# A change to a kernel

A Trainium2 kernel in raw Bass. Each change is traced through the code before it is run; then its result is given, and at the end why.

## The inputs

From the reference program:

~~~python
D_MODEL = 2048
BATCH = 1
SEQ = 256
DEPTH = 1
HEAD_DIM = 64
MOBA_HEADS = 16
MOBA_BLOCK = 256
MOBA_TOPK = 3
MOBA_Q_CHUNK = 128
SWA_Q_HEADS = 16
SWA_KV_HEADS = 4
SWA_WINDOW = 128
SWA_BLOCK = 128
N_GROUPS = 4
EXPERTS_PER_GROUP = 8
N_EXPERTS = N_GROUPS * EXPERTS_PER_GROUP
EXPERT_TOP_K = 2
D_EXPERT = D_MODEL // 4
MOE_BLOCK = 128
RMS_EPS = 1e-6
MOBA_W = MOBA_HEADS * HEAD_DIM
SWA_Q_W = SWA_Q_HEADS * HEAD_DIM
SWA_KV_W = SWA_KV_HEADS * HEAD_DIM
IN_SIZES = [MOBA_W, MOBA_W, MOBA_W, SWA_Q_W, SWA_KV_W, SWA_KV_W, D_MODEL, D_MODEL]
IN_COLS = sum(IN_SIZES)
kernel_name = "hybrid_moba_swa_sink_hiermoe_block"
_drawn_inputs = setup_inputs
def setup_inputs(seed: int = 0) -> dict:
    key = jax.random.key(seed)
    ks = jax.random.split(key, 20)
    L, D = DEPTH, D_MODEL
    f32 = jnp.float32
    nrm = lambda k, shape, fan_in: jax.random.normal(k, shape, f32) * fan_in ** -0.5
    gain = lambda k: 1.0 + 0.05 * jax.random.normal(k, (L, D), f32)
    return {
        "x": jax.random.normal(ks[0], (BATCH, SEQ, D), f32),
        "c": jax.random.normal(ks[1], (BATCH, D), f32),
        "w_ada": 0.5 * nrm(ks[2], (L, D, 6 * D), D),
        "b_ada": 0.02 * jax.random.normal(ks[3], (L, 6 * D), f32),
        "g_pre_mix": gain(ks[4]),
        "g_post_mix": gain(ks[5]),
        "w_in": nrm(ks[6], (L, D, IN_COLS), D),
        "swa_sinks": 0.5 * jax.random.normal(ks[7], (L, SWA_Q_HEADS), f32),
        "w_o_moba": nrm(ks[8], (L, MOBA_W, D), MOBA_W),
        "w_o_swa": nrm(ks[9], (L, SWA_Q_W, D), SWA_Q_W),
        "w_out": nrm(ks[10], (L, D, D), D),
        "g_pre_ffn": gain(ks[11]),
        "g_post_ffn": gain(ks[12]),
        "w_router_group": nrm(ks[13], (L, D, N_GROUPS), D),
        "b_router_group": 0.01 * jax.random.normal(ks[14], (L, N_GROUPS), f32),
        "w_router_expert": nrm(ks[15], (L, D, N_EXPERTS), D),
        "b_router_expert": 0.01 * jax.random.normal(ks[16], (L, N_EXPERTS), f32),
        "w_gate": nrm(ks[17], (L, N_EXPERTS, D, D_EXPERT), D),
        "w_up": nrm(ks[18], (L, N_EXPERTS, D, D_EXPERT), D),
        "w_down": nrm(ks[19], (L, N_EXPERTS, D_EXPERT, D), D_EXPERT),
    }
def setup_inputs(seed=0):
    import zlib
    import numpy as np
    out = dict(_drawn_inputs(seed))
    spreads = {}
    factors = {'g_post_ffn': 4.168}
    for name, (base, spread) in spreads.items():
        noise = np.random.default_rng([zlib.crc32(name.encode()), seed]).standard_normal(out[name].shape)
        drawn = base * np.exp(spread * noise) if base else spread * noise
        out[name] = __import__('jax').numpy.asarray(drawn.astype(out[name].dtype))
    for name, factor in factors.items():
        out[name] = (out[name] * factor).astype(out[name].dtype)
    return out
~~~

## The kernel

This version passes the check below. Parts that the changes do not touch are left out, as marked.

~~~python
import concourse.bass as bass
from concourse import mybir
F32 = mybir.dt.float32
F32R = mybir.dt.float32r
I32 = mybir.dt.int32
ALU = mybir.AluOpType
ACT = mybir.ActivationFunctionType
AX = mybir.AxisListType
P = 128
D = 2048
T = 256
TT = T // P
KB = D // P
NB = 512
DB = D // NB
# ... lines 16 to 20 left out
GROUPS, PER_GROUP = 4, 8
E = GROUPS * PER_GROUP
FE = 512
CAP = 64
# ... lines 25 to 33 left out
def decoder_block(nc, x, c, w_ada, b_ada, g_pre_mix, g_post_mix, w_in, swa_sinks, w_o_moba, w_o_swa, w_out,
                  g_pre_ffn, g_post_ffn, w_router_group, b_router_group, w_router_expert, b_router_expert,
                  w_gate, w_up, w_down, out):
    base = 16512
    def place(name, shape, dtype, at):
        return nc.alloc_sbuf_tensor_at(name, shape, dtype, offset=base + at)
    RING, V, XRES, SM = 0, 131072, 186368, 202752
    ring = place("ring", [P, 8, SLOT], F32, RING)
    xres = place("xres", [P, TT, D], F32, XRES)
    U0 = 65536
    hT_hi = place("hT_hi", [P, KB, T], F32R, U0)
    hT_lo = place("hT_lo", [P, KB, T], F32R, U0 + 16384)
    w_hi = place("w_hi", [P, SPLITS, NB], F32R, U0 + 32768)
    w_lo = place("w_lo", [P, SPLITS, NB], F32R, U0 + 40960)
    gates = place("gates", [P, TT, 2 * D], F32, U0 + 49152)
    gateA, gateB = gates[:, :, 0:D], gates[:, :, D:2 * D]
    xn = place("xn", [P, TT, KB, P], F32, U0 + 49152)
    qz = place("qz", [P, 2, 2, T], F32, XRES)
# ... lines 52 to 58 left out
    qk = place("qk", [P, 24, T], F32, V + 16384)
    vA = place("vA", [P, TT, HEADS * HD], F32, V + 40960)
    kB = place("kB", [P, KV, T], F32, V + 49152)
    vB = place("vB", [P, TT, KV * HD], F32, V + 53248)
    xnT = place("xnT", [P, KB, T], F32, V)
    yp = place("yp", [P, TT, KB, P], F32, V + 16384)
    y2 = place("y2", [P, TT, D], F32, V + 16384)
# ... lines 66 to 74 stand in the diff
    ye = place("ye", [P, D], F32, V + 40960)
    pick = place("pick", [P, TT, 2, CAP], F32, V + 49152)
    send = place("send", [P, T], F32, V + 50176)
    act = place("act", [P, 2, T], F32, V + 51200)
    actT = place("actT", [P, 2, 2, P], F32, V + 53248)
    mb = place("mb", [P, NB], F32, SM)
# ... lines 81 to 85 left out
    ident = place("ident", [P, P], F32, SM + 7680)
    msum_flat = place("msum", [P, 6 * KB], F32, SM + 8192)
    msum = msum_flat[:, :].rearrange("p (v k) -> p v k", k=KB)
    badac_flat = place("badac", [P, 6 * KB], F32, SM + 8576)
    badac = badac_flat[:, :].rearrange("p (v k) -> p v k", k=KB)
    gains_flat = place("gains", [P, 4 * KB], F32, SM + 8960)
    gains = gains_flat[:, :].rearrange("p (v k) -> p v k", k=KB)
# ... lines 93 to 98 stand in the diff
    nslope = place("nslope", [P, HEADS + 2], F32, SM + 9824)
    sink = place("sink", [P, HEADS], F32, SM + 9920)
    sel = place("sel", [P, 1], F32, SM + 10048)
    nsink = place("nsink", [P, HEADS], F32, SM + 9984)
    iota = place("iota", [P, T], F32, SM)
    wtok = place("wtok", [P, TT, 36], F32, SM + 1024)
    rank = place("rank", [P, TT, 34], F32, SM + 1312)
    wr = place("wr", [P, KB, 36], F32, SM + 1600)
    rbias = place("rbias", [P, 36], F32, SM + 3904)
    lg = place("lg", [P, TT, 36], F32, SM + 4064)
# ... lines 109 to 116 left out
    slot = place("slot", [P, 36], F32, SM + 5536)
    wsel = place("wsel", [P, 2], F32, SM + 5824)
    desc = place("desc", [P, E], F32, SM + 5696)
    upper = place("upper", [P, P], F32, SM + 6144)
    ones = place("ones", [P, P], F32, SM + 6656)
# ... lines 122 to 127 stand in the diff
    cmpj = place("cmpj", [P, 8, E], F32, V + 40960)
    eidf = place("eidf", [P, 8], F32, SM + 7552)
    bank = [nc.alloc_psum_tensor(f"bank{i}", [P, NB], F32) for i in range(8)]
    mod_rows = nc.dram_tensor("mod_rows", [4, D], F32, kind="Internal").ap()
    ada_v = w_ada[0].rearrange("(p h k) n -> p h k n", p=P, h=2)
# ... lines 133 to 142 left out
    def sem(name):
        return nc.alloc_semaphore(name)
    loaded = [sem(f"slot{s}_loaded") for s in range(8)]
    x_loaded, sink_loaded, rows_loaded, c_loaded, x_again = map(sem, (
        "x_loaded", "sink_loaded", "rows_loaded", "c_loaded", "x_again"))
    rows_T, cols_ready, vecs_T, vecs_rowed = map(sem, ("rows_T", "cols_ready", "vecs_T", "vecs_rowed"))
    c_sig, cond_ready, const_ready = map(sem, ("c_sig", "cond_ready", "const_ready"))
    ssq_done, inv_ready, rstd_ready = map(sem, ("ssq_done", "inv_ready", "rstd_ready"))
    xn_ready, xT_done, xT_evac = map(sem, ("xn_ready", "xT_done", "xT_evac"))
# ... lines 152 to 159 stand in the diff
        "pt_done", "pt_evac", "pv_done", "o_scaled", "ot_done", "ot_evac"))
# ... lines 161 to 168 stand in the diff
    acc_zero, picked, slots_done, slots_evac, got_done, got_evac = map(sem, (
        "acc_zero", "picked", "slots_done", "slots_evac", "got_done", "got_evac"))
    gu_half, sig_done, act_ready, aT_done, aT_evac = map(sem, (
        "gu_half", "sig_done", "act_ready", "aT_done", "aT_evac"))
    y_done, y_evac, send_ready, comb_done, comb_added = map(sem, (
        "y_done", "y_evac", "send_ready", "comb_done", "comb_added"))
    ov_go, ov_pick, ov_got, ov_in, ov_gu, ov_sig, ov_act, ov_aT, ov_aTe, ov_y, ov_ye, ov_comb = (
        sem(f"over_{n}") for n in ("go", "pick", "got", "in", "gu", "sig", "act", "aT", "aTe", "y", "ye", "comb"))
    acc_final, fin_ready, stored = sem("acc_final"), sem("fin_ready"), sem("stored")
# ... lines 178 to 180 left out
    C_GATES, C_O = 50, 82
    U_BLOCKS = 2 * KB
    U_GATES = U_BLOCKS + 7 * KB
    U_IN_END = U_GATES + 8 * KB
# ... lines 185 to 190 stand in the diff
        return ORDER[m % 8], m // 8 + 1
    def front(c):
        return c % 4, 16 * (c // 4 + 1)
    block = nc.Block()
    block.__enter__()
    @block.sync
    def _(sp):
# ... lines 198 to 202 left out
        def cols(v, hf, at):
            return v[:, hf, :, bass.ds(at, NB)]
        sp.dma_start(xres[:, :, :], x_v).then_inc(x_loaded, 16)
        for n in range(C_BLOCKS):
# ... lines 207 to 213 left out
            if part < 4:
                load(n % 4, cols(ada_v, part % 2, (part // 2) * D + q * NB))
            else:
                sp.dma_start(ring[:, n % 4, :].rearrange("p (k n) -> p k n", k=4),
                             in_q[:, q, :, COL_QA:COL_QA + 2 * NB]).then_inc(loaded[n % 4], 16)
        def in_block(n, col, sa, ada_to, split_to, last_split=True):
# ... lines 220 to 233 left out
        for b0, n, col in ((1, 1, COL_KA + NB), (2, 2, COL_QB), (4, 2, COL_VA)):
# ... lines 235 to 256 left out
        for n in range(16):
# ... lines 258 to 260 left out
            else:
                sp.wait_ge(split_ready, U_IN_END + 8 * (n - 3))
# ... lines 263 to 277 left out
        def expert_step(i, first):
            for m in range(24):
# ... lines 280 to 286 left out
                elif m < 6:
                    sp.wait_ge(split_used, U_END + CREDIT)
# ... lines 289 to 305 left out
        for t in range(TT):
            sp.wait_ge(fin_ready, t + 1)
            sp.dma_start(out_t[t], xres[:, t, :]).then_inc(stored, 16)
        sp.wait_ge(stored, 16 * TT)
    @block.gpsimd
    def _(pool):
# ... lines 312 to 332 left out
        pool.dma_start(sink[:, :], swa_sinks[0:1, :].broadcast_to([P, HEADS])).then_inc(sink_loaded, 16)
# ... lines 334 to 348 left out
        pool.dma_start(mod_rows.rearrange("v (k p) -> (v k) p", p=P), vrow[:, :]).then_inc(rows_stored, 16)
        pool.wait_ge(o_scaled, 17)
        pool.wait_ge(ot_evac, 17)
        pool.dma_start(xres[:, :, :], x_v).then_inc(x_again, 16)
        nc.gpsimd.iota(iota[:, :], pattern=[[1, T]], base=0, channel_multiplier=0,
# ... lines 354 to 358 left out
        nc.gpsimd.memset(ones[:, :], 1.0)
        nc.gpsimd.memset(upper[:, :], 1.0)
        pool.drain()
        for t in range(TT):
            nc.gpsimd.iota(wtok[:, t, 34:35], pattern=[[0, 1]], base=t * P, channel_multiplier=1,
                           allow_small_or_imprecise_dtypes=True)
# ... lines 365 to 373 stand in the diff
        for nb in range(DB):
            pool.wait_ge(gated, nb + 1)
            for t in range(TT):
                nc.gpsimd.tensor_tensor(
                    yp[:, t, nb * 4:(nb + 1) * 4, :],
                    gateA[:, t, nb * NB:(nb + 1) * NB].rearrange("p (k q) -> p k q", k=4),
                    gateB[:, t, nb * NB:(nb + 1) * NB].rearrange("p (k q) -> p k q", k=4), ALU.add)\
# ... lines 381 to 389 stand in the diff
    @block.scalar
    def _(sc_e):
        a = nc.scalar
        a_copy = lambda o, i_: a.activation(o, i_, ACT.Copy)
        def squares(n, src, buf):
            for t in range(TT):
                last = a.activation(buf, src[:, t, :], ACT.Square, accum_out=ssq[:, n, t:t + 1])
                sc_e.drain()
            last = sc_e.drain().then_inc(ssq_done, 1)
            sc_e.wait_ge(inv_ready, n + 1)
            a.activation(rstd[:, n, :], inv[:, n, :], ACT.Sqrt).then_inc(rstd_ready, 1)
# ... lines 401 to 408 left out
        squares(0, xres, gateA[:, 0, :])
        def ada_out(m):
            sc_e.wait_ge(ada_half, m * 2 + 2)
            sc_e.wait_ge(col_done, m + 1)
            a_copy(mb[:, :], bank[2][:, :]).then_inc(ada_evac, 1)
        def col_out(m, n):
            sc_e.wait_ge(col_done, m + 2)
            a_copy(msum_flat[:, bass.ds(n * 4, 4)], bank[2][:, 0:4]).then_inc(col_evac, 1)
        sc_e.sem_inc(col_evac, 1)
        for q in range(QUARTERS):
# ... lines 419 to 422 left out
            for k in range(4 * q, 4 * q + 4):
                if k % 4 == 0:
                    sc_e.wait_ge(xT_evac, 8)
                a.activation(xnT[:, k, :], xnT[:, k, :], ACT.Identity, bias=msum[:, 0, k:k + 1],
                             scale=colA[:, k:k + 1]).then_inc(xnT_mod, 1)
        def block_out(u_end, dst, banks=(0, 1), func=ACT.Copy):
            sc_e.wait_ge(split_used, u_end + CREDIT)
# ... lines 430 to 432 left out
        for n in range(2):
            block_out(U_BLOCKS, lambda t: qk[:, 4 * n + 2 * t:4 * n + 2 * t + 2, :].rearrange("p a t -> p (a t)"),
                      banks=((0, 1), (3, 4))[n])
# ... lines 436 to 447 left out
        sc_e.wait_ge(split_used, U_GATES + CREDIT)
# ... lines 449 to 452 left out
        a_copy(vB[:, :, :], bank[1][:, :].rearrange("p (t n) -> p t n", t=TT)).then_inc(block_evac, 1)
# ... lines 454 to 458 left out
        def exps(R, r, i):
# ... lines 460 to 462 left out
            for hh in range(2):
                for t, cut in ((0, t0), (1, t1)):
                    last = a.activation(sc[:, b, hh, cut], sc[:, b, hh, cut], ACT.Exp, scale=0.125,
                                        bias=nm[:, b, hh, t:t + 1], accum_out=den[:, b, hh, t:t + 1])
                if b == 1:
                    head = i * 4 + ((r // 2) * 2 + hh)
                    a.activation(esink[:, b, hh, :], nm[:, b, hh, :], ACT.Exp,
                                        bias=sink[:, bass.ds(head, 1)])
            sc_e.drain().then_inc(exped, 1)
        def pt_out(R, hh):
            sc_e.wait_ge(pt_done, R * 2 + (hh + 3))
            sc_e.wait_ge(pv_done, R * 2 + hh)
            a_copy(pT[:, hh, :], bank[5][:, 0:3 * P]).then_inc(pt_evac, 1)
        def ot_out(R, r, i):
            blk = i * 2 + (r // 2 + (0 if r % 2 == 0 else 16))
            sc_e.wait_ge(ot_done, R + 2)
            a_copy(qk[:, bass.ds(blk, 1), :].rearrange("p a t -> p (a t)"), bank[7][:, 0:T]).then_inc(ot_evac, 1)
        exps(0, 0, 0)
        with sc_e.Fori(0, 4) as i:
            for r in range(4):
# ... lines 483 to 491 left out
                if r % 2 == 1:
                    sc_e.wait_ge(split_used, i * 32 + (U_GATES + 16 * (r // 2 + 1) + CREDIT))
                    for t in range(TT):
                        last = a.activation(gates[:, t, bass.ds(i * 2 * NB + (r // 2) * NB, NB)], bank[t][:, :],
                                            ACT.Copy)
                    last.then_inc(block_evac, 1)
        sc_e.wait_ge(vecs_T, 1)
        a_copy(vrow[:, :], bank[2][0:4 * KB, 0:P]).then_inc(vecs_rowed, 1)
        sc_e.wait_ge(block_evac, 17)
        for nb in range(DB):
            for t in range(TT):
                cut = gates[:, t, :].rearrange("p (m n) -> p m n", m=2)[:, :, nb * NB:(nb + 1) * NB]
                last = a.activation(cut, cut, ACT.Sigmoid)
            last.then_inc(gate_ready, 1)
        for g in range(8):
            t, kq = g // 4, g % 4
            sc_e.wait_ge(yT_done, g + 1)
            a_copy(hT_hi[:, 4 * kq:4 * kq + 4, t * P:(t + 1) * P],
                   bank[g % 4][:, :].rearrange("p (k q) -> p k q", k=4)).then_inc(yT_hi, 1)
# ... lines 511 to 537 stand in the diff
                sc_e.wait_ge(aT_done, r + 1)
                a.activation(act[:, e, :], bank[e][:, 0:T], ACT.Sigmoid).then_inc(sig_done, 1)
            gather_out(r + 1)
            sc_e.wait_ge(aT_done, r + 2)
            a_copy(actT[:, :, :, :].rearrange("p e c s -> p (e c s)"), bank[2][:, :]).then_inc(aT_evac, 1)
            for nb in range(DB):
                sc_e.wait_ge(y_done, r * 4 + (nb + 1))
                sc_e.wait_ge(comb_done, r * 8 + (2 * nb + 2))
                a_copy(ye[:, nb * NB:(nb + 1) * NB], bank[3 + nb % 2][:, :]).then_inc(y_evac, 1)
        with sc_e.Fori(0, E // 4) as i:
            for x2 in range(2):
                pair(i * 2 + x2)
        sc_e.wait_ge(tables_ready, 2)
        n_over = sc_e.value_load(whole[0:1, 8:9], min_val=0, max_val=MAX_OVER)
        with sc_e.If(n_over > 0):
# ... lines 553 to 561 stand in the diff
                sc_e.wait_ge(ov_aT, j + 1)
                a_copy(actT[:, 0, :, :].rearrange("p c s -> p (c s)"), bank[2][:, 0:T]).then_inc(ov_aTe, 1)
                sc_e.wait_ge(ov_y, j + 1)
                for nb in range(DB):
                    last = a_copy(ye[0:CAP, nb * NB:(nb + 1) * NB], bank[3 + nb][0:CAP, :])
                last.then_inc(ov_ye, 1)
        sc_e.wait_ge(acc_final, 1)
        squares(3, acc, dump[:, :])
    @block.tensor
    def _(pe):
        mm, tr = nc.tensor.matmul, nc.tensor.transpose
        pe.sem_inc(split_used, CREDIT)
# ... lines 574 to 580 left out
        def ada(m, at):
            pe.wait_ge(col_evac, m + 1)
            for hf, (s, count) in enumerate(at):
                pe.wait_ge(loaded[s], count)
                for kk in range(8):
                    k = hf * 8 + kk
                    g = kk % 4
                    last = mm(bank[2][32 * g:32 * g + 32, :], condb[:, k, :], ring[:, s, kk * NB:(kk + 1) * NB],
                              start=(k < 4), stop=(k >= 12))
                last.then_inc(ada_half, 1)
        def col(m):
            pe.wait_ge(ada_evac, m + 1)
            for q in range(4):
                last = mm(bank[2][:, q:q + 1], mb[:, q * P:(q + 1) * P], sel[:, :], start=True, stop=True)
            last.then_inc(col_done, 1)
        def split_mm(o_of, hi, lo, k, b, start, stop):
            for t in range(TT):
                cut = slice(t * P, (t + 1) * P)
# ... lines 599 to 601 left out
            last.then_inc(split_used, 1)
        def split_mm_T(outs, k, b, start, stop):
            for blk in range(4):
                o = outs[blk // 2][:, (blk % 2) * T:(blk % 2 + 1) * T]
                cut = slice(blk * P, (blk + 1) * P)
# ... lines 607 to 610 left out
            last.then_inc(split_used, 1)
# ... lines 612 to 614 left out
        tr(bank[7][:, P:P + 4 * KB], grow[:, :], ident[0:4 * KB, 0:4 * KB]).then_inc(rows_T, 1)
        pe.wait_ge(cond_ready, 1)
        for q in range(QUARTERS):
            for part in range(2):
                ada(2 * q + part, [front(5 * q + 2 * part), front(5 * q + 2 * part + 1)])
                if q == 0 and part == 0:
                    for g in range(8):
                        t, kq = g // 4, g % 4
# ... lines 623 to 654 left out
        for k in range(KB):
# ... lines 656 to 659 left out
            for blk in range(2):
                o = bank[0][:, blk * T:(blk + 1) * T]
                cut = slice(blk * P, (blk + 1) * P)
# ... lines 663 to 665 left out
            for t in range(TT):
                o = bank[1][:, t * T:(t + 1) * T]
                cut = slice(t * P, (t + 1) * P)
# ... lines 669 to 671 left out
            last.then_inc(split_used, 1)
# ... lines 673 to 675 left out
        def scores(R, r, i):
# ... lines 677 to 679 left out
            for hh in range(2):
                o = bank[SB[hh]]
                q0, q1 = qz[:, b, hh, 0:P], qz[:, b, hh, P:T]
                if b == 0:
                    kk = i * 2 + (8 + r // 2)
# ... lines 685 to 724 left out
        with pe.Fori(0, 4) as i:
            for half in range(2):
# ... lines 727 to 731 left out
                for w in range(2):
# ... lines 733 to 742 left out
                    if w == 0:
                        col(m)
# ... lines 745 to 747 left out
        pe.wait_ge(vecs_ready, 1)
        pe.wait_ge(col_evac, ADA_BLOCKS + 1)
        tr(bank[2][0:4 * KB, 0:P], vecs[:, :, :].rearrange("p v k -> p (v k)"), ident[:, :]).then_inc(vecs_T, 1)
# ... lines 751 to 753 left out
        for nb in range(DB):
            if nb >= 2:
                pe.wait_ge(gated, nb - 1)
            for m in range(2):
                pe.wait_ge(oT_split, m + 1)
                outs = bank[4 * (nb % 2) + 2 * m:4 * (nb % 2) + 2 * m + 2]
                for kk in range(8):
                    pe.wait_ge(split_ready, U_IN_END + nb * 16 + m * 8 + kk + 1)
                    b = kk % SPLITS
                    split_mm(lambda t: outs[t][:, :], hT_hi, hT_lo, m * 8 + kk, b, kk == 0, kk == 7)
        pe.wait_ge(y_added, DB * TT)
        pe.wait_ge(gated, DB)
        for g in range(8):
            t, kq = g // 4, g % 4
            if g >= 4:
                pe.wait_ge(yT_ready, g - 3)
            for q in range(4):
                last = tr(bank[g % 4][:, q * P:(q + 1) * P], yp[:, t, 4 * kq + q, :], ident[:, :])
# ... lines 772 to 798 stand in the diff
        pe.wait_ge(rconst_ready, 1)
        mm(bank[5][:, 0:E], upper[:, :], em[:, 0, :], start=True, stop=True)
        mm(bank[5][:, E:2 * E], ones[:, :], em[:, 0, :], start=True, stop=False)
        mm(bank[5][:, E:2 * E], upper[:, :], em[:, 1, :], start=False, stop=True)
        mm(bank[5][:, 2 * E:3 * E], ones[:, :], em[:, 0, :], start=True, stop=False)
        mm(bank[5][:, 2 * E:3 * E], ones[:, :], em[:, 1, :], start=False, stop=True).then_inc(rank_done, 1)
        def gather(r1, first=False):
            pe.wait_ge(picked, r1 + 1)
            if not first:
                pe.wait_ge(got_evac, r1 * 4)
            for t in range(TT):
                last = mm(bank[7][:, 0:36], pick[:, t, :, :].rearrange("p e s -> p (e s)"), wtok[:, t, :],
# ... lines 811 to 823 stand in the diff
        gather(0, first=True)
        def uses(s, i3, more):
            return i3 * 48 + 16 * (FRONT_USES[s] + more)
        def gate_up(slots, o, got):
            for hf in range(2):
# ... lines 829 to 832 left out
                for kk in range(8):
                    k = hf * 8 + kk
                    for g in range(2):
                        last = mm(o[CAP * g:CAP * g + CAP, :].rearrange("p (m n) -> p m n", m=2), got(k),
                                  both[:, :, kk, g * T:(g + 1) * T], start=(k == 0), stop=(k == KB - 1))
                yield last
        def pair(r, i, x2):
            for e in range(2):
                pe.wait_ge(act_ready, r * 2 + (e + 1))
                if e == 0:
                    pe.wait_ge(got_evac, r * 4 + 4)
                sl = [(e_chunk(12 * x2 + 4 * e + q)[0],
                       uses(e_chunk(12 * x2 + 4 * e + q)[0], i, e_chunk(12 * x2 + 4 * e + q)[1])) for q in range(4)]
                for last in gate_up(sl, bank[e], lambda k: xeT[:, k, CAP * e:CAP * e + CAP]):
                    last.then_inc(gu_half, 1)
            gather(r + 1)
            for e in range(2):
# ... lines 850 to 852 left out
                for cb in range(2):
                    last = tr(bank[2][:, (2 * e + cb) * P:(2 * e + cb + 1) * P], act[:, e, cb * P:(cb + 1) * P],
# ... lines 855 to 889 left out
        with pe.If(n_over > 0):
            pe.wait_ge(got_evac, 4 * (E // 2 + 1))
            with pe.Fori(0, n_over) as j:
# ... lines 893 to 895 left out
                for k in range(KB):
                    for t in range(TT):
                        last = mm(bank[5 + k // 8][:, (k % 8) * CAP:(k % 8 + 1) * CAP], h[:, t, k, :],
# ... lines 899 to 903 left out
                for last in gate_up(sl, bank[0], lambda k: xeT[:, k, 0:CAP]):
# ... lines 905 to 907 left out
                for cb in range(2):
                    last = tr(bank[2][:, cb * P:(cb + 1) * P], act[:, 0, cb * P:(cb + 1) * P], ident[:, :])
# ... lines 910 to 913 left out
                for nb in range(DB):
                    for g in range(2):
                        for cb in range(2):
                            last = mm(bank[3 + nb][0:CAP, :], actT[:, 0, cb, CAP * g:CAP * g + CAP],
                                      ring[:, ORDER[4 + g], cb * D + nb * NB:cb * D + (nb + 1) * NB],
# ... lines 919 to 921 left out
                for nb in range(DB):
                    for t in range(TT):
                        last = mm(bank[2 * nb + t][:, :], send[0:CAP, t * P:(t + 1) * P],
                                  ye[0:CAP, nb * NB:(nb + 1) * NB], start=True, stop=True)
                last.then_inc(ov_comb, 1)
# ... lines 927 to 934 stand in the diff
            dve.wait_ge(rstd_ready, n + 1)
        dve.sem_inc(biased, 1)
        dve.sem_inc(o_scaled, 1)
        dve.sem_inc(act_ready, 2)
        dve.sem_inc(comb_added, 2)
        dve.wait_ge(const_ready, 1)
        v.tensor_reduce(sel[:, :], ident[:, 0:97:32], AX.X, ALU.add)
        dve.wait_ge(c_sig, 1)
        v.tensor_tensor(cc[:, 2, :], cc[:, 0, :], cc[:, 1, :], ALU.mult)
        dve.drain()
        v.tensor_copy(condb[:, :, :], cc[:, 2, :].unsqueeze(2).broadcast_to([P, KB, 32])).then_inc(cond_ready, 1)
# ... lines 946 to 952 stand in the diff
        for g in range(8):
            t, kq = g // 4, g % 4
            dve.wait_ge(xT_done, g + 1)
            v.tensor_copy(xnT[:, 4 * kq:4 * kq + 4, t * P:(t + 1) * P],
                          bank[5 + g % 2][:, :].rearrange("p (k q) -> p k q", k=4)).then_inc(xT_evac, 1)
        def split_steps(s, count, u, k0=0, k1=8):
            if k0 == 0:
                dve.wait_ge(loaded[s], count)
            hi_of = lambda k: w_hi[:, k % SPLITS, :]
            for k in range(k0, k1 + 1):
                if k < k1:
                    dve.wait_ge(split_used, u + (k + 1))
                    v.tensor_copy(hi_of(k), ring[:, s, k * NB:(k + 1) * NB]).then_inc(hi_done, 1)
                if k > k0:
                    dve.wait_ge(hi_done, u + k)
                    v.tensor_tensor(w_lo[:, (k - 1) % SPLITS, :], ring[:, s, (k - 1) * NB:k * NB],
                                    hi_of(k - 1).bitcast(F32), ALU.subtract).then_inc(split_ready, 1)
        for q in range(QUARTERS):
            cut = slice(4 * q, 4 * q + 4)
            dve.wait_ge(col_evac, 2 * q + 3)
            v.tensor_tensor(msum[:, 0:2, cut], msum[:, 0:2, cut], badac[:, 0:2, cut], ALU.add)
            dve.drain()
            v.scalar_tensor_tensor(colA[:, cut], msum[:, 1, cut], 1.0, gains[:, 0, cut], ALU.add, ALU.mult)\
                .then_inc(colA_ready, 1)
            dve.wait_ge(xnT_mod, 4 * (q + 1))
            v.tensor_copy(hT_hi[:, cut, :], xnT[:, cut, :])
            dve.drain()
            v.tensor_tensor(hT_lo[:, cut, :], xnT[:, cut, :], hT_hi[:, cut, :].bitcast(F32), ALU.subtract)\
                .then_inc(hT_ready, 1)
            split_steps(*front(5 * q + 4), 8 * q)
# ... lines 983 to 992 left out
        def bias_max(R, r, i):
# ... lines 994 to 1007 left out
            if b == 0:
                v.tensor_scalar(nm[:, b, :, :], mx[:, b, :, :], -0.125, None, ALU.mult).then_inc(nm_ready, 1)
# ... lines 1010 to 1042 left out
        for n, m, g in ((0, 2, 1), (3, 5, 3)):
            v.tensor_tensor(vecs[:, n, :], msum[:, m, :], gains[:, g, :], ALU.mult)
        v.tensor_copy(vecs[:, 1, :], msum[:, 3, :])
        v.scalar_tensor_tensor(vecs[:, 2, :], msum[:, 4, :], 1.0, gains[:, 2, :], ALU.add, ALU.mult)
        dve.drain().then_inc(vecs_ready, 1)
        dve.wait_ge(ot_evac, 17)
        dve.wait_ge(split_used, U_IN_END + CREDIT)
        for m in range(2):
            src = qk[:, 16 * m:16 * m + 8, :]
            cut = slice(8 * m, 8 * m + 8)
            v.tensor_copy(hT_hi[:, cut, :], src)
            dve.drain()
            v.tensor_tensor(hT_lo[:, cut, :], src, hT_hi[:, cut, :].bitcast(F32), ALU.subtract).then_inc(oT_split, 1)
        def gate_out(nb):
            dve.wait_ge(gate_ready, nb + 1)
            dve.wait_ge(split_used, U_IN_END + 16 * (nb + 1) + CREDIT)
            for m, gt in ((0, gateA), (1, gateB)):
                for t in range(TT):
                    cut = gt[:, t, nb * NB:(nb + 1) * NB]
                    last = v.tensor_tensor(cut, cut, bank[4 * (nb % 2) + 2 * m + t][:, :], ALU.mult)
            last.then_inc(gated, 1)
        for n in range(8):
            split_steps(*front(C_O + n), U_IN_END + 8 * n, 0, 4)
            if n % 2 == 0 and n > 0:
                gate_out(n // 2 - 1)
            split_steps(*front(C_O + n), U_IN_END + 8 * n, 4, 8)
        gate_out(DB - 1)
        for g in range(8):
            t, kq = g // 4, g % 4
            dve.wait_ge(yT_hi, g + 1)
# ... lines 1073 to 1096 stand in the diff
            v.tensor_tensor(tmp, vals, wide(top, n), ALU.is_equal)
            dve.drain()
            v.tensor_tensor(tmp, tmp, order.unsqueeze(1).broadcast_to([P, TT, n]), ALU.mult)
            dve.drain()
            v.tensor_reduce(m3[:, 3, :], tmp, AX.X, ALU.max)
            dve.drain()
            v.tensor_tensor(hot, tmp, wide(m3[:, 3, :], n), ALU.is_equal)
# ... lines 1104 to 1111 stand in the diff
        v.tensor_tensor(ex[:, :, 0:GROUPS], lg[:, :, 0:GROUPS], wide(m3[:, 0, :], GROUPS), ALU.subtract)
        first_of(goh[:, :, :], lg[:, :, 0:GROUPS], m3[:, 0, :], desc[:, 0:GROUPS], tg[:, :, :], GROUPS)
        v.tensor_scalar(tg[:, :, :], goh[:, :, :], -1.0, 1e30, ALU.add, ALU.mult)
        dve.drain()
        for t in range(TT):
            v.tensor_tensor(em[:, t, :].rearrange("p (g e) -> p g e", g=GROUPS),
                            lg[:, t, GROUPS:36].rearrange("p (g e) -> p g e", g=GROUPS),
                            tg[:, t, :].unsqueeze(2).broadcast_to([P, GROUPS, PER_GROUP]), ALU.add)
        dve.drain()
        v.tensor_reduce(m3[:, 1, :], em[:, :, :], AX.X, ALU.max)
        dve.drain()
        first_of(oh1[:, :, :], em[:, :, :], m3[:, 1, :], desc[:, :], te[:, :, :], E)
        v.scalar_tensor_tensor(em[:, :, :], oh1[:, :, :], -3e30, em[:, :, :], ALU.mult, ALU.add)
        dve.drain()
        v.tensor_reduce(m3[:, 2, :], em[:, :, :], AX.X, ALU.max)
# ... lines 1127 to 1130 left out
        v.tensor_tensor(em[:, :, :], oh1[:, :, :], oh2[:, :, :], ALU.add)
        dve.drain().then_inc(hot_ready, 1)
        dve.wait_ge(ex_done, 1)
        v.tensor_reduce(m3[:, 0, :], ex[:, :, 0:GROUPS], AX.X, ALU.add)
        dve.drain()
        v.scalar_tensor_tensor(m3[:, 0, :], ex[:, :, 4], 1.0, m3[:, 0, :], ALU.add, ALU.mult)
# ... lines 1137 to 1139 left out
        v.tensor_tensor(m3[:, 2, :], m3[:, 1, :], ex[:, :, 4], ALU.mult)
        v.tensor_tensor(oh1[:, :, :], oh1[:, :, :], wide(m3[:, 1, :], E), ALU.mult)
# ... lines 1142 to 1151 left out
        def pick_pair(r1, first=False):
            if not first:
                dve.wait_ge(got_done, r1 * 4)
# ... lines 1155 to 1160 left out
        pick_pair(0, first=True)
# ... lines 1162 to 1189 left out
        def pair(r):
# ... lines 1191 to 1199 left out
            for e in range(2):
# ... lines 1201 to 1203 left out
                v.tensor_tensor(act[:, e, :], act[:, e, :], bank[e][:, T:2 * T], ALU.mult).then_inc(act_ready, 1)
            for nb in range(DB):
                for t in range(TT):
                    dve.wait_ge(comb_done, r * 8 + (nb * 2 + t + 9))
                    cut = acc[:, t, nb * NB:(nb + 1) * NB]
                    v.tensor_tensor(cut, cut, bank[5 + t][:, :], ALU.add).then_inc(comb_added, 1)
# ... lines 1210 to 1216 left out
        with dve.If(n_over > 0):
            dve.wait_ge(got_done, 4 * (E // 2 + 1))
            with dve.Fori(0, n_over) as j:
                v.tensor_scalar(te[:, :, :], over[:, :, :], -0.5, None, ALU.is_gt)
                v.tensor_scalar(oh1[:, :, :], over[:, :, :], CAP - 0.5, None, ALU.is_lt)
                dve.drain()
                v.tensor_tensor(te[:, :, :], te[:, :, :], oh1[:, :, :], ALU.mult)
                dve.drain()
                v.scalar_tensor_tensor(oh1[:, :, :], over[:, :, :], 1.0, te[:, :, :], ALU.add, ALU.mult)
                v.tensor_tensor(oh2[:, :, :], wtok[:, :, 0:E], te[:, :, :], ALU.mult)
                dve.drain()
                v.tensor_reduce(rover[:, :], oh1[:, :, :], AX.X, ALU.add)
                v.tensor_reduce(tover[:, :, 0], oh2[:, :, :], AX.X, ALU.add)
                v.tensor_copy(tover[:, :, 1], wtok[:, :, 34])
                v.tensor_scalar(over[:, :, :], over[:, :, :], -float(CAP), None, ALU.add)
                dve.drain()
                v.tensor_scalar(rover[:, :], rover[:, :], -1.0, None, ALU.add)
                dve.drain()
                for t in range(TT):
                    last = v.tensor_scalar(pick[:, t, 0, :], iota[:, 0:CAP], rover[:, t:t + 1], None, ALU.is_equal)
                last.then_inc(ov_pick, 1)
                dve.wait_ge(ov_in, j + 1)
                v.tensor_scalar(send[0:CAP, :], iota[0:CAP, :], slot[0:CAP, 1:2], slot[0:CAP, 0:1],
                                ALU.is_equal, ALU.mult)
                dve.wait_ge(ov_sig, j + 1)
                v.tensor_tensor(act[:, 0, :], act[:, 0, :], bank[0][:, 0:T], ALU.mult)
                dve.drain()
                v.tensor_tensor(act[:, 0, :], act[:, 0, :], bank[0][:, T:2 * T], ALU.mult).then_inc(ov_act, 1)
                dve.wait_ge(ov_comb, j + 1)
                for nb in range(DB):
                    for t in range(TT):
                        cut = acc[:, t, nb * NB:(nb + 1) * NB]
# ... lines 1249 to 1255 stand in the diff
            dve.drain()
            v.tensor_tensor(xres[:, t, :], xres[:, t, :], acc[:, t, :], ALU.add).then_inc(fin_ready, 1)
    block.__exit__(None, None, None)
_INS = ["x", "c", "w_ada", "b_ada", "g_pre_mix", "g_post_mix", "w_in", "swa_sinks", "w_o_moba", "w_o_swa", "w_out",
        "g_pre_ffn", "g_post_ffn", "w_router_group", "b_router_group", "w_router_expert", "b_router_expert",
        "w_gate", "w_up", "w_down"]
def kernel(**inputs):
# ... lines 1263 to 1272 left out
    out = nc.dram_tensor("out_0", (1, T, D), F32, kind="ExternalOutput").ap()
# ... lines 1274 to 1276 left out
~~~

## The check

Each version is built for the chip and then run in the instruction-level simulator with its race detector on. The run must end, and the outputs must be finite and agree with the reference within bounds. A version can fail by a data race, a semaphore race, a deadlock, NaN or inf, wrong values, a read of memory that it has not written, or a refusal by the build. The simulator fills memory that was never written with NaN and refuses most reads of bytes that still belong to an earlier tile.

## Change 1, to the kernel above

~~~diff
--- before.py
+++ after.py
@@ -66,9 +66,8 @@
     h = place("h", [P, TT, KB, P], F32, V + 16384)
     acc = place("acc", [P, TT, D], F32, V)
     rowGm = place("rowGm", [P, D], F32, V)
-    rowAf = place("rowAf", [P, D], F32, V + 8192)
-    rowSf = place("rowSf", [P, D], F32, V + 32768)
-    h2T = place("h2T", [P, KB, T], F32, V + 32768)
+    dump_y = place("dump_y", [P, D], F32, V + 8192)
+    x2T = place("x2T", [P, KB, T], F32, V + 32768)
     dump = place("dump", [P, D], F32, V + 40960)
     xeT = place("xeT", [P, KB, P], F32, V + 32768)
     rowGf = place("rowGf", [P, D], F32, V + 32768)
@@ -93,6 +92,9 @@
     vecs = place("vecs", [P, 4, KB], F32, SM + 9216)
     colA = place("colA", [P, KB], F32, SM + 9472)
     cc = place("cc", [P, 3, KB], F32, SM + 9536)
+    gainF = place("gainF", [P, KB], F32, SM + 9472)
+    shiftF = place("shiftF", [P, KB], F32, SM + 9536)
+    ssq_part = place("ssq_part", [P, TT, DB], F32, SM + 10080)
     ssq = place("ssq", [P, 4, TT], F32, SM + 9728)
     inv = place("inv", [P, 4, TT], F32, SM + 9760)
     rstd = place("rstd", [P, 4, TT], F32, SM + 9792)
@@ -122,6 +124,8 @@
     over = place("over", [P, TT, E], F32, SM + 7168)
     tover = place("tover", [P, TT, 2], F32, SM + 7424)
     rover = place("rover", [P, TT], F32, SM + 7456)
+    swr = place("swr", [P, KB, 36], F32, V + 40960)
+    swp = place("swp", [P, 36], F32, SM + 4064)
     cnt = place("cnt", [P, E], F32, SM + 4064)
     cum = place("cum", [P, E], F32, SM + 4192)
     whole = place("whole", [P, 16], I32, SM + 7488)
@@ -152,8 +156,8 @@
     ada_half, ada_evac, col_done, col_evac = map(sem, ("ada_half", "ada_evac", "col_done", "col_evac"))
     colA_ready, xnT_mod, hT_ready = map(sem, ("colA_ready", "xnT_mod", "hT_ready"))
     hi_done, split_ready, split_used, block_evac = map(sem, ("hi_done", "split_ready", "split_used", "block_evac"))
-    vecs_ready, rows_stored, rowm_loaded, rowf_loaded = map(sem, (
-        "vecs_ready", "rows_stored", "rowm_loaded", "rowf_loaded"))
+    vecs_ready, rows_stored, rowm_loaded, colf_loaded, rowf_loaded = map(sem, (
+        "vecs_ready", "rows_stored", "rowm_loaded", "colf_loaded", "rowf_loaded"))
     qz_zero, qz_ready, scored, biased, nm_ready, exped = map(sem, (
         "qz_zero", "qz_ready", "scored", "biased", "nm_ready", "exped"))
     pt_done, pt_evac, pv_done, o_scaled, ot_done, ot_evac = map(sem, (
@@ -161,8 +165,10 @@
     gate_ready = sem("gate_ready")
     oT_split, gated, y_added, yT_done, yT_hi, yT_ready = map(sem, (
         "oT_split", "gated", "y_added", "yT_done", "yT_hi", "yT_ready"))
-    y2_evac, x2_ready, h_ready, h2T_done, h2T_evac = map(sem, (
-        "y2_evac", "x2_ready", "h_ready", "h2T_done", "h2T_evac"))
+    y2_squared, y2_evac, x2_ready, h_ready, x2T_done, x2T_evac = map(sem, (
+        "y2_squared", "y2_evac", "x2_ready", "h_ready", "x2T_done", "x2T_evac"))
+    x2T_evac1 = sem("x2T_evac1")
+    shift_in, shift_done = map(sem, ("shift_in", "shift_done"))
     router_loaded, rconst_ready, logits_done, ex_in, ex_done, hot_ready, rank_done, tables_ready = map(sem, (
         "router_loaded", "rconst_ready", "logits_done", "ex_in", "ex_done", "hot_ready", "rank_done",
         "tables_ready"))
@@ -185,6 +191,7 @@
     U_O_END = U_IN_END + 2 * DB * 8
     U_END = U_O_END + DB * KB
     CREDIT = SPLITS
+    FIRST_GATHER = (0, 1, 3, 4)
     def slot4(s):
         return ring[:, s, :].rearrange("p (k n) -> p k n", k=8)
     def e_chunk(m):
@@ -365,9 +372,9 @@
         nc.gpsimd.affine_select(out=upper[:, :], in_=upper[:, :], compare_op=ALU.is_gt, fill=0.0, base=0,
                                 pattern=[[1, P]], channel_multiplier=-1)
         pool.drain().then_inc(rconst_ready, 1)
-        pool.dma_start(wr[:, :, 0:GROUPS], w_router_group[0].rearrange("(p k) n -> p k n", k=KB))\
+        pool.dma_start(wr[:, :, 0:GROUPS], w_router_group[0].rearrange("(k p) n -> p k n", p=P))\
             .then_inc(router_loaded, 16)
-        pool.dma_start(wr[:, :, GROUPS:36], w_router_expert[0].rearrange("(p k) n -> p k n", k=KB))\
+        pool.dma_start(wr[:, :, GROUPS:36], w_router_expert[0].rearrange("(k p) n -> p k n", p=P))\
             .then_inc(router_loaded, 16)
         pool.dma_start(rbias[:, 0:GROUPS], b_router_group[0:1, :].broadcast_to([P, GROUPS])).then_inc(router_loaded, 16)
         pool.dma_start(rbias[:, GROUPS:36], b_router_expert[0:1, :].broadcast_to([P, E])).then_inc(router_loaded, 16)
@@ -381,9 +388,11 @@
                     .then_inc(y_added, 1)
         pool.wait_ge(y_added, DB * TT)
         pool.wait_ge(rows_stored, 16)
-        for n, row in ((0, rowGm), (2, rowAf), (1, rowSf)):
-            pool.dma_start(row[:, :], mod_rows[n:n + 1, :].broadcast_to([P, D])).then_inc(rowm_loaded, 16)
-        pool.wait_ge(h_ready, TT)
+        pool.dma_start(rowGm[:, :], mod_rows[0:1, :].broadcast_to([P, D])).then_inc(rowm_loaded, 16)
+        for n, col in ((2, gainF), (1, shiftF)):
+            pool.dma_start(col[:, :], mod_rows[n].rearrange("(p k) -> p k", k=KB)).then_inc(colf_loaded, 16)
+        pool.wait_ge(y2_evac, DB)
+        pool.wait_ge(ssq_done, 2)
         nc.gpsimd.memset(acc[:, :, :], 0.0).then_inc(acc_zero, 1)
         pool.wait_ge(acc_final, 1)
         pool.dma_start(rowGf[:, :], mod_rows[3:4, :].broadcast_to([P, D])).then_inc(rowf_loaded, 16)
@@ -511,27 +520,41 @@
         for nb in range(DB):
             sc_e.wait_ge(split_used, U_O_END + 16 * (nb + 1) + CREDIT)
             for t in range(TT):
-                last = a_copy(y2[:, t, nb * NB:(nb + 1) * NB], bank[4 + 2 * (nb % 2) + t][:, :])
-            last.then_inc(y2_evac, 1)
-        sc_e.wait_ge(y2_evac, DB)
-        squares(1, y2, dump[:, :])
-        sc_e.wait_ge(x2_ready, 1)
-        squares(2, xres, dump[:, :])
-        for g in range(8):
-            t, kq = g // 4, g % 4
-            sc_e.wait_ge(h2T_done, g + 1)
-            a_copy(h2T[:, 4 * kq:4 * kq + 4, t * P:(t + 1) * P],
-                   bank[g % 4][:, :].rearrange("p (k q) -> p k q", k=4)).then_inc(h2T_evac, 1)
+                a.activation(dump_y[:, 0:NB], bank[4 + 2 * (nb % 2) + t][:, :], ACT.Square,
+                             accum_out=ssq_part[:, t, nb:nb + 1])
+                sc_e.drain()
+            sc_e.drain().then_inc(y2_squared, 1)
+        sc_e.wait_ge(inv_ready, 2)
+        a.activation(rstd[:, 1, :], inv[:, 1, :], ACT.Sqrt).then_inc(rstd_ready, 1)
+        for g in range(DB):
+            sc_e.wait_ge(x2T_done, g + 1)
+            a_copy(x2T[:, 4 * g:4 * g + 4, 0:P], bank[g][:, :].rearrange("p (k q) -> p k q", k=4))\
+                .then_inc(x2T_evac, 1)
+        for t in range(TT):
+            sc_e.wait_ge(x2_ready, DB * (t + 1))
+            a.activation(dump_y[:, :], xres[:, t, :], ACT.Square, accum_out=ssq[:, 2, t:t + 1])
+            sc_e.drain()
+        sc_e.drain().then_inc(ssq_done, 1)
+        sc_e.wait_ge(inv_ready, 3)
+        a.activation(rstd[:, 2, :], inv[:, 2, :], ACT.Sqrt).then_inc(rstd_ready, 1)
+        sc_e.drain()
+        for t in range(TT):
+            a.activation(h[:, t, :, :], xres[:, t, :].rearrange("p (q k) -> p k q", k=KB), ACT.Copy,
+                         scale=rstd[:, 2, t:t + 1]).then_inc(h_ready, 1)
         sc_e.wait_ge(ex_in, 1)
         a.activation(ex[:, :, :], ex[:, :, :], ACT.Exp).then_inc(ex_done, 1)
-        def gather_out(r1):
+        def gather_out(r1, banks=(7, 7, 7, 7)):
             sc_e.wait_ge(slots_done, r1 + 1)
             a_copy(slot[:, :], bank[7][:, 0:36]).then_inc(slots_evac, 1)
             for g in range(4):
                 sc_e.wait_ge(got_done, r1 * 4 + (g + 1))
-                a_copy(xeT[:, 4 * g:4 * g + 4, :], bank[7][:, :].rearrange("p (k s) -> p k s", k=4))\
-                    .then_inc(got_evac, 1)
-        gather_out(0)
+                for kk in range(4):
+                    k = 4 * g + kk
+                    last = a.activation(xeT[:, k, :], bank[banks[g]][:, kk * P:(kk + 1) * P], ACT.Identity,
+                                        bias=shiftF[:, k:k + 1], scale=gainF[:, k:k + 1])
+                last.then_inc(got_evac, 1)
+        sc_e.wait_ge(colf_loaded, 32)
+        gather_out(0, FIRST_GATHER)
         def pair(r):
             for e in range(2):
                 sc_e.wait_ge(gu_half, r * 4 + 2 * (e + 1))
@@ -553,9 +576,9 @@
             with sc_e.Fori(0, n_over) as j:
                 sc_e.wait_ge(ov_got, j + 1)
                 a_copy(slot[0:CAP, 0:2], bank[7][0:CAP, 0:2])
-                for n in range(2):
-                    last = a_copy(xeT[:, 8 * n:8 * n + 8, 0:CAP],
-                                  bank[5 + n][:, :].rearrange("p (k s) -> p k s", k=8))
+                for k in range(KB):
+                    last = a.activation(xeT[:, k, 0:CAP], bank[5 + k // 8][:, (k % 8) * CAP:(k % 8 + 1) * CAP],
+                                        ACT.Identity, bias=shiftF[:, k:k + 1], scale=gainF[:, k:k + 1])
                 last.then_inc(ov_in, 1)
                 sc_e.wait_ge(ov_gu, j + 1)
                 a.activation(act[:, 0, :], bank[0][:, 0:T], ACT.Sigmoid).then_inc(ov_sig, 1)
@@ -772,27 +795,32 @@
             last.then_inc(yT_done, 1)
         pe.wait_ge(yT_ready, 8)
         for nb in range(DB):
+            if nb == 2:
+                pe.wait_ge(shift_in, 1)
+                pe.wait_ge(rconst_ready, 1)
+                mm(bank[0][:, 0:36], ones[:, :], swp[:, :], start=True, stop=True).then_inc(shift_done, 1)
             if nb >= 2:
                 pe.wait_ge(y2_evac, nb - 1)
+                pe.wait_ge(y2_squared, nb - 1)
             for k in range(KB):
                 pe.wait_ge(split_ready, U_O_END + nb * 16 + k + 1)
                 split_mm(lambda t: bank[4 + 2 * (nb % 2) + t][:, :], hT_hi, hT_lo, k, k % SPLITS, k == 0,
                          k == KB - 1)
+        pe.wait_ge(shift_in, 2)
         for g in range(8):
             t, kq = g // 4, g % 4
-            if g == 0:
-                pe.wait_ge(h_ready, TT)
-            if g >= 4:
-                pe.wait_ge(h2T_evac, g - 3)
+            pe.wait_ge(x2_ready, g + 1)
             for q in range(4):
-                last = tr(bank[g % 4][:, q * P:(q + 1) * P], h[:, t, 4 * kq + q, :], ident[:, :])
-            last.then_inc(h2T_done, 1)
-        pe.wait_ge(h2T_evac, 8)
-        pe.wait_ge(router_loaded, 64)
-        pe.wait_ge(y2_evac, DB)
+                k = 4 * kq + q
+                last = tr(bank[g][:, q * P:(q + 1) * P], xres[:, t, k * P:(k + 1) * P], ident[:, :])
+            last.then_inc(x2T_done, 1)
         for t in range(TT):
             for k in range(KB):
-                last = mm(bank[4][:, t * 64:t * 64 + 36], h2T[:, k, t * P:(t + 1) * P], wr[:, k, :],
+                if t == 0 and k % 4 == 0:
+                    pe.wait_ge(x2T_evac, k // 4 + 1)
+                if t == 1 and k % 4 == 0:
+                    pe.wait_ge(x2T_evac1, k // 4 + 1)
+                last = mm(bank[t][:, 0:36], x2T[:, k, t * P:(t + 1) * P], wr[:, k, :],
                           start=(k == 0), stop=(k == KB - 1))
         last.then_inc(logits_done, 1)
         pe.wait_ge(hot_ready, 1)
@@ -811,13 +839,16 @@
                           start=(t == 0), stop=(t == TT - 1))
             last.then_inc(slots_done, 1)
             for g in range(4):
-                if g == 0:
+                if first:
+                    pe.wait_ge(h_ready, TT)
+                elif g == 0:
                     pe.wait_ge(slots_evac, r1 + 1)
                 else:
                     pe.wait_ge(got_evac, r1 * 4 + g)
+                o = bank[FIRST_GATHER[g] if first else 7]
                 for kk in range(4):
                     for t in range(TT):
-                        last = mm(bank[7][:, kk * P:(kk + 1) * P], h[:, t, 4 * g + kk, :],
+                        last = mm(o[:, kk * P:(kk + 1) * P], h[:, t, 4 * g + kk, :],
                                   pick[:, t, :, :].rearrange("p e s -> p (e s)"), start=(t == 0), stop=(t == TT - 1))
                 last.then_inc(got_done, 1)
         pe.wait_ge(tables_ready, 1)
@@ -927,8 +958,8 @@
     @block.vector
     def _(dve):
         v = nc.vector
-        def inverse(n):
-            dve.wait_ge(ssq_done, n + 1)
+        def inverse(n, squared):
+            dve.wait_ge(ssq_done, squared)
             v.tensor_scalar(inv[:, n, :], ssq[:, n, :], 1.0 / D, EPS, ALU.mult, ALU.add)
             dve.drain()
             v.reciprocal(inv[:, n, :], inv[:, n, :]).then_inc(inv_ready, 1)
@@ -946,7 +977,7 @@
         dve.wait_ge(rows_T, 1)
         v.tensor_copy(badac_flat[:, :], bank[7][:, 0:6 * KB])
         v.tensor_copy(gains_flat[:, :], bank[7][:, P:P + 4 * KB])
-        inverse(0)
+        inverse(0, 1)
         for t in range(TT):
             v.tensor_scalar(xn[:, t, :, :], xres[:, t, :].rearrange("p (k q) -> p k q", k=KB),
                             rstd[:, 0, t:t + 1], None, ALU.mult).then_inc(xn_ready, 1)
@@ -1073,24 +1104,48 @@
             cut = (slice(None), slice(4 * kq, 4 * kq + 4), slice(t * P, (t + 1) * P))
             v.tensor_tensor(hT_lo[cut], bank[g % 4][:, :].rearrange("p (k q) -> p k q", k=4),
                             hT_hi[cut].bitcast(F32), ALU.subtract).then_inc(yT_ready, 1)
+        def router_weights():
+            dve.wait_ge(router_loaded, 64)
+            col = lambda n: vecs[:, n, :].unsqueeze(2).broadcast_to([P, KB, 36])
+            v.tensor_tensor(swr[:, :, :], wr[:, :, :], col(1), ALU.mult)
+            dve.drain()
+            v.tensor_reduce(swp[:, :], swr[:, :, :].rearrange("p k n -> p n k"), AX.X, ALU.add).then_inc(shift_in, 1)
+            v.tensor_tensor(wr[:, :, :], wr[:, :, :], col(2), ALU.mult)
+        def y_out(nb):
+            dve.wait_ge(split_used, U_O_END + 16 * (nb + 1) + CREDIT)
+            for t in range(TT):
+                cut = slice(nb * NB, (nb + 1) * NB)
+                last = v.tensor_tensor(y2[:, t, cut], bank[4 + 2 * (nb % 2) + t][:, :], rowGm[:, cut], ALU.mult)
+            last.then_inc(y2_evac, 1)
         for n in range(8, 16):
-            split_steps(*front(C_O + n), U_IN_END + 8 * n)
-        dve.wait_ge(rowm_loaded, 48)
+            split_steps(*front(C_O + n), U_IN_END + 8 * n, 0, 4)
+            if n == 8:
+                dve.wait_ge(rconst_ready, 1)
+                router_weights()
+            elif n == 10:
+                dve.wait_ge(rowm_loaded, 16)
+            if n % 2 == 0 and n > 8:
+                y_out(n // 2 - 5)
+            if n == 14:
+                dve.wait_ge(shift_done, 1)
+                v.tensor_tensor(rbias[:, :], rbias[:, :], bank[0][:, 0:36], ALU.add).then_inc(shift_in, 1)
+            split_steps(*front(C_O + n), U_IN_END + 8 * n, 4, 8)
+        y_out(DB - 1)
         dve.wait_ge(x_again, 16)
-        inverse(1)
+        dve.wait_ge(y2_squared, DB)
+        v.tensor_reduce(ssq[:, 1, :], ssq_part[:, :, :], AX.X, ALU.add)
+        dve.drain()
+        inverse(1, 1)
         for t in range(TT):
-            v.scalar_tensor_tensor(y2[:, t, :], y2[:, t, :], rstd[:, 1, t:t + 1], rowGm[:, :], ALU.mult, ALU.mult)
-        dve.drain()
-        v.tensor_tensor(xres[:, :, :], xres[:, :, :], y2[:, :, :], ALU.add)
-        dve.drain().then_inc(x2_ready, 1)
-        by_block = lambda ap: ap.rearrange("p (q k) -> p k q", k=KB)
-        inverse(2)
-        for t in range(TT):
-            v.scalar_tensor_tensor(h[:, t, :, :], by_block(xres[:, t, :]), rstd[:, 2, t:t + 1],
-                                   by_block(rowAf[:, :]), ALU.mult, ALU.mult)
-        dve.drain()
-        for t in range(TT):
-            v.tensor_tensor(h[:, t, :, :], h[:, t, :, :], by_block(rowSf[:, :]), ALU.add).then_inc(h_ready, 1)
+            for nb in range(DB):
+                cut = slice(nb * NB, (nb + 1) * NB)
+                v.scalar_tensor_tensor(xres[:, t, cut], y2[:, t, cut], rstd[:, 1, t:t + 1], xres[:, t, cut],
+                                       ALU.mult, ALU.add).then_inc(x2_ready, 1)
+        for g in range(DB):
+            dve.wait_ge(x2T_done, DB + g + 1)
+            v.tensor_copy(x2T[:, 4 * g:4 * g + 4, P:T], bank[DB + g][:, :].rearrange("p (k q) -> p k q", k=4))\
+                .then_inc(x2T_evac1, 1)
+        inverse(2, 2)
         def wide(ap, n):
             return ap.unsqueeze(2).broadcast_to([P, TT, n])
         def first_of(hot, vals, top, order, tmp, n):
@@ -1104,8 +1159,9 @@
             dve.drain()
         dve.wait_ge(rconst_ready, 1)
         dve.wait_ge(logits_done, 1)
-        v.tensor_tensor(lg[:, :, :], bank[4][:, 0:P].rearrange("p (t n) -> p t n", t=TT)[:, :, 0:36],
-                        rbias[:, :].unsqueeze(1).broadcast_to([P, TT, 36]), ALU.add)
+        for t in range(TT):
+            v.scalar_tensor_tensor(lg[:, t, :], bank[t][:, 0:36], rstd[:, 2, t:t + 1], rbias[:, :], ALU.mult,
+                                   ALU.add)
         dve.drain()
         v.tensor_reduce(m3[:, 0, :], lg[:, :, 0:GROUPS], AX.X, ALU.max)
         dve.drain()
@@ -1249,7 +1305,7 @@
                         last = v.tensor_tensor(cut, cut, bank[2 * nb + t][:, :], ALU.add)
                 last.then_inc(ov_go, 1)
         dve.drain().then_inc(acc_final, 1)
-        inverse(3)
+        inverse(3, 3)
         dve.wait_ge(rowf_loaded, 16)
         for t in range(TT):
             v.scalar_tensor_tensor(acc[:, t, :], acc[:, t, :], rstd[:, 3, t:t + 1], rowGf[:, :], ALU.mult, ALU.mult)
~~~

### Trace

1. The hunks, in order.
   - Placement: `rowAf`, `rowSf` and `h2T` go. `dump_y` (V+8192) and `x2T` (V+32768) come.
   - New small tiles: `gainF`, `shiftF`, `ssq_part`, `swr`, `swp`.
   - Semaphores: `colf_loaded`, `y2_squared`, `x2T_*`, `x2T_evac1`, `shift_in`, `shift_done`. Constant: `FIRST_GATHER`.
   - Pool: `wr` loads as `(k p)`; one row and two column loads; the acc memset gets new waits.
   - ScalarE: squares from PSUM, half the x2T evacuation, `h`, and an affine gather evacuation, also in the overflow loop.
   - TensorE: shift product in bank 0, transposes of `xres` into banks 0 to 7, logits in banks 0 and 1, first gather in four banks.
   - VectorE: `inverse(n, squared)`, `router_weights`, `y_out`, the residual, the other half of x2T, and logits scaled by `rstd`.

2. Space. `ssq_part` has 2*4*4 = 32 bytes at SM+10080 and ends at 16512+202752+10112 = 229376, exactly 224 KiB. `sel` ends at SM+10052. `gainF` lies on `colA`; `shiftF` (64 bytes) lies inside `cc` (192 bytes). Both old tiles are dead: Pool writes after `y_added`, which follows `gated` and therefore the early VectorE waits on `xnT_mod`. This fits.

3. Layout. `msum` column n*4+q holds d = k*128+p, so `vecs` does too. `wr` as `(k p) n -> p k n` and the transposes of `xres[:, t, k*P:(k+1)*P]` use the same d. `h` uses `p (q k) -> p k q`, so d = q*16+k, and `gainF` as `(p k) -> p k` gives d = p*16+k on partition q. The indices agree.

4. Algebra. Old logits are (x·rstd·A + S)·W + b. New ones are rstd·(x·(A∘W)) + (b + S·W). `swp` sums over k, and `ones` sums over partitions and broadcasts. `col(1)` is shift and `col(2)` is gain; `swr` reads `wr` before `wr` is scaled. An empty expert slot now carries the shift instead of 0, but the printed overflow `send` multiplies by the slot weight, and an empty slot's `pick` column gives weight 0. The ordinary `send` lines are left out. The terms match.

5. Bytes of the new scratch. `gates` covers U0+49152 to V+16384, hence `rowGm` and `dump_y` too. ScalarE first writes `dump_y` after `split_used` U_O_END+16+CREDIT. TensorE reaches that only after `pe.wait_ge(y_added, DB * TT)`, so Pool has finished reading the gates. `swr` at V+40960 is on dead `vA`; x2T covers it later, after `shift_in` 1 and the transposes. `swp` is under `lg`, which is written after `logits_done`, behind the shift product. Lines 81 to 85, which may hold older tiles there, are left out.

6. w_out loop, by hand with SPLITS = 4 (w_hi is 8192 bytes). `split_steps(...,0,4)` copies hi 0..3 and makes lo 0..3; the second call makes 4..7.
   - n=10 middle: `y_out(0)` needs 16 units used, all supplied by n=8,9.
   - n=12 middle: `y_out(1)` needs 32 units. TensorE nb=1 has no evacuation wait.
   - TensorE nb=2 waits `shift_in` 1 (n=8), `y2_evac` 1 and `y2_squared` 1, all available.
   - n=14: units 48..51 need nb=2 finished; then `y_out(2)` and `shift_done` are available. TensorE nb=3 needs `y2_evac` 2, given at n=12.
   - End: `y_out(3)` needs 64.

   No cycle appears. `rowm_loaded` 16 needs only earlier work.

7. Banks 4 to 7. ScalarE does `a.activation(dump_y[:, 0:NB], bank[4 + 2 * (nb % 2) + t]...)` and VectorE does `v.tensor_tensor(y2[:, t, cut], bank[4 + 2 * (nb % 2) + t]...)`, both released by the same `split_used` value. Are they ordered? For nb=3 nothing stands between them and both begin on bank 6. Both are reads of the same data, so no value depends on order. The Trainium skill on PSUM says two different engines on one bank × quadrant at once collide on silicon, reads against reads included. Against a later write, each has its semaphore: TensorE waits both `y2_evac` and `y2_squared`. Whether the simulator's detector counts two reads is not shown; this stays an open risk.

8. Bank 0. The shift product at nb=2 follows `yT_ready` 8, so both readers of the yT transposes are finished. VectorE reads it at n=14 after `shift_done`. TensorE rewrites bank 0 only after `shift_in` 2. The second increment also stands behind the scaled `wr`, so the logits read finished weights.

9. x2T. `x2_ready` counts 1..8; g=0 needs 1, g=7 needs 8. Banks 6 and 7 were squared before VectorE issued the first residual, since it passed `y2_squared` 4, and evacuated by its own `y_out(DB - 1)`, which the drain after the reduce completes. ScalarE evacuates g=0..3, VectorE g=4..7, each with its own semaphore, into disjoint column halves. Logits t=0, k=0 into bank 0 waits `x2T_evac` 1, the bank's reader; t=1 writes bank 1 after count 4. This closes.

10. Norm counts. `ssq_done` becomes 1 (norm 0), 2 (norm 2), 3 (norm 3); `inverse(1,1)` relies on `y2_squared` 4 and a drain after the reduce. `inv_ready` still reaches 4, matching `squares(3,...)`. ScalarE drains between writing `rstd[:, 2]` and using it as a scale, which the skill's stale-scale warning requires.

11. `h` and `acc`. `h` lies on y2, whose last read is the residual, before `inv_ready` 3. Pool's memset covers `rowGm` and `dump_y`; `y2_evac` 4 ends the first's readers, `ssq_done` 2 the second's last write. The copy with a per-partition scale is an ordinary ScalarE operand form; the skill gives it for ACTIVATE.

12. First gather. Banks 0, 1, 3, 4 were read by the logits and x2T work, ended by `hot_ready`, `x2T_evac` 4 and `x2T_evac1` 4; bank 7 likewise. `h_ready` 2 precedes the reads. gate_up on bank 0 waits `got_evac` 4, still four increments per round. `colf_loaded` 32 precedes the affine. xeT overwrites x2T only after logits.

13. Weighing. Data, counts and banks close in all printed places. The riskiest new access is the pair of concurrent PSUM reads in step 7; its hazards against writes are closed by `pe.wait_ge(y2_squared, nb - 1)` and `dve.wait_ge(y2_squared, DB)`. If read against read is judged a bank conflict, that would be the first failure, at w_out. The forecast leans to a pass with that reservation.

Verdict before the run: it passes the check (chance of passing: 62 in 100).

### Result

The version was refused by the build.

~~~text
AssertionError: SBUF tensor ssq_part_100 [229344, 229376) overlaps the runtime-reserved last 8 bytes [229368, 229376) of each SBUF partition; it must end at or below offset 229368
  line 1330, in kernel: decoder_block(nc, *args, out)
  line 97, in decoder_block: ssq_part = place("ssq_part", [P, TT, DB], F32, SM + 10080)
  line 39, in place: return nc.alloc_sbuf_tensor_at(name, shape, dtype, offset=base + at)
~~~

## Trying a fix

The build refuses `ssq_part`: its bytes [229344, 229376) enter the reserved last 8 bytes, [229368, 229376), of each partition. `place` adds `base` 16512 and `SM` 202752 to 10080, giving 229344; TT * DB fp32 values take 32 bytes. The `ssq_part` line in change 1 sets this off. Trace step 2 had the end right but took all 224 KiB as usable. The other new tiles end lower.

A repair needs 32 bytes ending by 229368 that nothing live shares. `cc` spans SM+9536 to SM+9728, and `shiftF` takes only its first 64 bytes. SM+9600 therefore falls inside `cc[:, 1, :]`, last read before `cond_ready`. Here the former owner and its last read are printed.

~~~diff
--- before.py
+++ after.py
@@ -95,5 +95,5 @@
     gainF = place("gainF", [P, KB], F32, SM + 9472)
     shiftF = place("shiftF", [P, KB], F32, SM + 9536)
-    ssq_part = place("ssq_part", [P, TT, DB], F32, SM + 10080)
+    ssq_part = place("ssq_part", [P, TT, DB], F32, SM + 9600)
     ssq = place("ssq", [P, 4, TT], F32, SM + 9728)
     inv = place("inv", [P, 4, TT], F32, SM + 9760)
~~~

`ssq_part` now covers SM+9600 to SM+9632, or 228864 to 228896, clear of the reserved bytes, of `shiftF` and of `ssq`. Its first ScalarE write waits on `split_used` far behind the product that consumed `condb`, so the old `cc` reads are over. The new risk is a left-out tile on those bytes. Faults hidden behind the build, such as the concurrent PSUM reads of trace step 7, weigh more; a pass is likelier than not. Chance of passing: 73 in 100.

The patched version failed with a data race.

~~~text
PsumBankConflict: PSUM bank conflict (core 0): DVE READ(bank4) and the earlier Activation READ(bank4) both use PSUM bank 4, partitions 0-31, and nothing orders them: the earlier instruction is Activation instruction #261 and engine DVE is only synchronized with Activation instructions through #260. Two engines may not access one 2048-byte PSUM bank within the same 32-partition quadrant at the same time, reads included and whether or not their bytes overlap (here partitions 0-127 on Activation and 0-127 on DVE): the bank is one single-ported RAM per partition and the hardware does not arbitrate. On trn2 the NEFF runs to completion and NRT reports TRAINIUM_NC_ERROR_TYPE_PSUM_COLLISION (NRT_EXEC_COMPLETED_WITH_ERR, code 1004), a colliding read can return corrupted data and a colliding Activation or DVE write is mostly dropped; measured for every pairing of a PE write, an Activation read or write and a DVE read or write in one block, clean across quadrants and across banks. Order the two with a semaphore wait, or put them on different banks. (neuron-cc's scheduler fences such pairs, in a
~~~

### A second try, on top of the first

The placement fault is gone: the version builds and runs, and the conflict which that refusal hid now shows, the pair left open in trace step 7. The message, cut at its end, names a DVE READ of bank 4 against Activation instruction #261, with DVE synchronized only through #260. After 16 more `split_used` units, both ScalarE's Square into `ssq_part` and VectorE's multiply in `y_out` start on `bank[4 + 2 * (nb % 2) + t]`. Change 1 gave these banks two readers and no wait between them.

Every `nb` has the slip, in both banks. `y2_squared` is posted by a drain after both squares, so `y_out(nb)` must wait for nb + 1. One wait there covers all four calls; the existing wait for DB comes only after `y_out(DB - 1)`.

~~~diff
--- before.py
+++ after.py
@@ -1114,4 +1114,5 @@
         def y_out(nb):
             dve.wait_ge(split_used, U_O_END + 16 * (nb + 1) + CREDIT)
+            dve.wait_ge(y2_squared, nb + 1)
             for t in range(TT):
                 cut = slice(nb * NB, (nb + 1) * NB)
~~~

The drain's increment puts both Squares of a pass before VectorE's first read of either bank. No cycle forms: ScalarE's pass waits only on `split_used`, already required by `y_out`, and TensorE still waits on `y2_evac` and `y2_squared` before reusing the banks. The x2T evacuations use separate banks per engine and the logits wait for them. What remains is a later fault in the gather or a left-out line, so a pass is likely. Chance of passing: 80 in 100.

The patched version passed the check.

The run confirms both edits together: the build accepts `ssq_part` in its new place, and the two engines' reads of banks 4 to 7, now ordered, no longer stop the check; the patched version was not run on a chip. The wait cures the second fault. One wait per `nb` orders slightly more than the rule asks: the `t` = 0 read also waits for the square of the `t` = 1 bank. No run tested a hunk of change 1 alone.

## Why change 1 failed

The rule that decides the refusal comes from the message: an SBUF tensor must end at or below the start of the bytes reserved for the runtime. Before the change the highest printed tile, `sel`, ended at SM+10052, below that limit.

Behind the refusal stood a second fault, under a rule that the Trainium skill's PSUM page gives: two engines may not access one bank within one 32-partition quadrant at once, reads included. Before the change ScalarE alone read these w_out banks: it copied them into `y2`, and VectorE worked on that copy after `ssq_done`.

On a chip. The build refuses this version, so no program exists and nothing reaches a chip.

The trace in hindsight. Step 2 went wrong. It computed the right end, "16512+202752+10112 = 229376, exactly 224 KiB", and closed with "This fits". It assumed that every byte of the active partition may be allocated. The printed code gives a hint only: the highest tile printed before the change, `sel`, stops short of the limit, and the new tile is the first printed one to touch the very last byte. Zero margin called for doubt rather than a closed step.

Step 7 named the second fault, the two unordered PSUM reads of one bank, but left it as a risk. Its sentence "Both are reads of the same data, so no value depends on order" is false on a chip: the message of the first patch says that a colliding read can return corrupted data. The run of the first patch shows that the check counts two reads as a conflict, already in bank 4. Step 13 kept the reservation, yet still wrote that "Data, counts and banks close in all printed places" and leaned to a pass: the waits it quotes guard only later writes and the final reduce. In the patched version `dve.wait_ge(y2_squared, nb + 1)` puts the VectorE reads after the squares.

To carry over. When a change places an SBUF tensor at a hand-computed offset near the end of the partition, add up its last byte and compare it with 229368, not with 229376, since the builder reserves the last 8 bytes of each partition for the runtime. When a change lets two engines access one PSUM bank within the same 32-partition quadrant, reads included, check that something orders the two accesses; if nothing does, add a semaphore wait or put them on different banks.
